# A change to a kernel

A Trainium2 kernel in Tile. Each change is traced through the code before it is run; then its result is given, and at the end why.

## The inputs

From the reference program:

~~~python
D_MODEL = 1024
BATCH = 1
SEQ = 1024
DEPTH = 1
CHUNK = 64
D_SHORT = D_MODEL
D_CONF = D_MODEL
SHORT_K = 3
CONF_K = 31
D_FF = -(-8 * D_MODEL // (3 * 256)) * 256
N_MOD = 6
EPS = 1e-6
LN_EPS = 1e-5
SPLITS = (D_SHORT, 2 * D_SHORT, 3 * D_SHORT,
          3 * D_SHORT + D_CONF, 3 * D_SHORT + 2 * D_CONF,
          3 * D_SHORT + 2 * D_CONF + D_MODEL)
D_IN = 3 * D_SHORT + 2 * D_CONF + 2 * D_MODEL
kernel_name = 'hybrid_shortconv_conformer_gated_block'
_drawn_inputs = setup_inputs
def setup_inputs(seed: int = 0) -> dict:
    key = jax.random.key(seed)
    ks = jax.random.split(key, 20)
    n = jax.random.normal
    d = D_MODEL
    return {
        'x': n(ks[0], (BATCH, SEQ, d), jnp.float32),
        'c': n(ks[1], (BATCH, d), jnp.float32),
        'w_ada': n(ks[2], (DEPTH, d, N_MOD * d), jnp.float32) * (0.5 * d ** -0.5),
        'b_ada': n(ks[3], (DEPTH, N_MOD * d), jnp.float32) * 0.02,
        'norm_mix_g': 1.0 + 0.05 * n(ks[4], (DEPTH, d), jnp.float32),
        'w_in': n(ks[5], (DEPTH, d, D_IN), jnp.float32) * d ** -0.5,
        'conv_short_w': n(ks[6], (DEPTH, SHORT_K, D_SHORT), jnp.float32) * SHORT_K ** -0.5,
        'w_short_out': n(ks[7], (DEPTH, D_SHORT, d), jnp.float32) * D_SHORT ** -0.5,
        'conv_conf_w': n(ks[8], (DEPTH, CONF_K, D_CONF), jnp.float32) * CONF_K ** -0.5,
        'conv_conf_b': n(ks[9], (DEPTH, D_CONF), jnp.float32) * 0.02,
        'conf_ln_g': 1.0 + 0.05 * n(ks[10], (DEPTH, D_CONF), jnp.float32),
        'conf_ln_b': n(ks[11], (DEPTH, D_CONF), jnp.float32) * 0.02,
        'w_conf_out': n(ks[12], (DEPTH, D_CONF, d), jnp.float32) * D_CONF ** -0.5,
        'w_o': n(ks[13], (DEPTH, d, d), jnp.float32) * d ** -0.5,
        'norm_ffn_g': 1.0 + 0.05 * n(ks[14], (DEPTH, d), jnp.float32),
        'w_ffn_in': n(ks[15], (DEPTH, d, 2 * D_FF), jnp.float32) * d ** -0.5,
        'w_ffn_out': n(ks[16], (DEPTH, D_FF, d), jnp.float32) * D_FF ** -0.5,
        'final_norm_g': 1.0 + 0.05 * n(ks[17], (d,), jnp.float32),
    }
def setup_inputs(seed=0):
    import zlib
    import numpy as np
    out = dict(_drawn_inputs(seed))
    spreads = {}
    factors = {'norm_mix_g': 3.012,
     'conv_conf_b': 25.169,
     'conf_ln_g': 46.514,
     'conf_ln_b': 64.0,
     'norm_ffn_g': 4.231}
    for name, (base, spread) in spreads.items():
        noise = np.random.default_rng([zlib.crc32(name.encode()), seed]).standard_normal(out[name].shape)
        drawn = base * np.exp(spread * noise) if base else spread * noise
        out[name] = __import__('jax').numpy.asarray(drawn.astype(out[name].dtype))
    for name, factor in factors.items():
        out[name] = (out[name] * factor).astype(out[name].dtype)
    return out
~~~

## The kernel

This version passes the check below. Parts that the changes do not touch are left out, as marked.

~~~python
from contextlib import ExitStack, contextmanager
import numpy as np
import concourse.bass as bass
import concourse.tile as tile
from concourse import mybir
from concourse._compat import with_exitstack
F32 = mybir.dt.float32
F32R = mybir.dt.float32r
AF = mybir.ActivationFunctionType
ALU = mybir.AluOpType
P = 128
D = 1024
T = 1024
H = 512
KC = D // P
DFF = 2816
FC = DFF // P
SK = 3
CK = 31
EPS = 1e-6
LN_EPS = 1e-5
V_GMIX, V_GFFN, V_GFIN, V_LNG, V_LNB, V_CB = (8 * i for i in range(6))
V_SW = 48
V_CW = V_SW + SK * KC
V_ADA = V_CW + CK * KC
NV = V_ADA + 48
ADA_ORDER = [b for k in range(KC) for b in (8 + k, k)] + list(range(16, 48))
LEAD = 7
GATES = 3
BEGUN = 2
WHOLE = 3
CLOCK = (10, 3, (5,), 9, 4)
KEPT = 3
SECOND = [*range(KC - KEPT, KC), *range(KC - KEPT)]
SQ_PARTS = (4, 2, 2)
X1_AT = 5
SUM_AT = (X1_AT + 1, 1)
AHEAD = 2
S2_AT = (2, 3, 4)
PAIRS = [
# ... lines 41 to 45 left out
CONV_FROM, CONV_DUALS = 1.0, 11.2
NORM_AT = (1, 2)
RSTD_AT = 3
LAG = 2
APART = 3
POOL_LAST = (1, 4, 7)
PRODUCTS = "1265734"
GROUPS = 3, 4, 4
FIRST = [sum(GROUPS[:g]) for g in range(len(GROUPS))]
PIECES = [(0, 512), (512, 256), (768, 256)]
LAST_PRODUCTS = "12674"
FILL = 248
@with_exitstack
def block_kernel(ctx: ExitStack, tc: tile.TileContext, x0, xT, c, vecs, ada, w_first, w_plain, w_duals,
                 w_short, w_conf, w_o, w_fi, w_fo0, w_fo1, outT):
    nc = tc.nc
    def pool(name, bufs, **kw):
        return ctx.enter_context(tc.tile_pool(name=name, bufs=bufs, **kw))
    def open_pool(name, bufs, stack=None, **kw):
        p = tc.tile_pool(name=name, bufs=bufs, reuse_waits="tile", **kw)
        return p, (stack.enter_context(p) if stack else p.__enter__())
    def close(*pools):
        for p, _ in reversed(pools):
            p.__exit__(None, None, None)
# ... lines 70 to 82 left out
    def ps_tile(name):
        return psp.tile([P, H], F32, tag="ps", name=name)
    def ps2_tile(name):
        return ps2p.tile([P, H], F32, tag="ps2", name=name)
    def hl_tile(name, dt=F32R):
        return tp.tile([P, H], dt, tag="t", name=name)
    def s_tile(name, dt=F32):
        return hl_tile(name, dt)
    def g_tile(name):
        return gsp.tile([P, H], F32, tag="gs", name=name)
    def f32(t):
        return t.bitcast(F32)
    halves = (slice(0, H), slice(H, T))
    nc.gpsimd.memset(fill.tile([P, FILL], F32, name="fill"), 0.0)
    vec = cp.tile([P, NV], F32, name="vec")
    cs = cp.tile([P, D], F32, name="cs")
    ones = cp.tile([P, P], F32, name="ones")
    nc.vector.memset(ones, 1.0)
    eps1 = cp.tile([P, 1], F32, name="eps1")
    nc.vector.memset(eps1, EPS)
    eps2 = cp.tile([P, 1], F32, name="eps2")
    nc.vector.memset(eps2, LN_EPS)
    mod = cp.tile([P, 48], F32, name="mod")
    naff1 = cp.tile([P, KC], F32, name="naff1")
    aff2 = cp.tile([P, KC], F32, name="aff2")
    ng = cp.tile([P, V_LNG], F32, name="ng")
    wsum = cp.tile([P, CK // 2 * KC], F32, name="wsum")
    def col(base, k):
        return vec[:, base + k : base + k + 1]
    def modc(i):
        return mod[:, i : i + 1]
    raws = [rawp] * 3 + [rawbp] * 2
    def raw_tile(n=1024, home=None):
        if home is None:
            raws.append(raws.pop(0))
        return (home or raws[-1]).tile([P, 1024], F32, tag="raw", name="raw")[:, :n]
    def load(src, n=1024, home=None):
        raw = raw_tile(n, home)
        with tc.issue_after(x1_load[0]) if x1_load else ExitStack():
            load.ins = nc.sync.dma_start(raw, src).ins
        return raw
    x1_load = []
    pool_los = []
    def weights(src, n=1024, after=(), lo_engine=nc.vector):
        return split_w(load(src, n), n, after, lo_engine)
    def split_w(raw, n, after=(), lo_engine=nc.vector):
        wh = whp.tile([P, 1024], F32R, tag="wh", name="wh")[:, :n]
        wl = wlp.tile([P, 1024], F32R, tag="wl", name="wl")[:, :n]
        with ExitStack() as order:
            for ins in after:
                order.enter_context(tc.issue_after(ins))
            hi = nc.scalar.copy(wh, raw)
            lo = lo_engine.tensor_tensor(wl, raw, f32(wh), ALU.subtract)
        split_w.hi, split_w.lo = hi.ins, lo.ins
        if n == T and lo_engine is nc.gpsimd:
            pool_los.append((hi.ins, lo.ins))
        return wh, wl
    def dual_units(mats, n, early=0, eng=nc.vector):
        a = {}
        def get(*blocks):
            for b in blocks:
                a[b] = load(mats[("11", "12", "21", "22").index(b)], n)
        def sums(which, after=None):
            if "1" in which:
                a["s1"] = a["22"] if early == 2 else raw_tile(n)
                eng.tensor_tensor(a["s1"], a["21"], a["22"], ALU.add)
            with tc.issue_after(after) if after else ExitStack():
                if "3" in which:
                    eng.tensor_tensor(a["21"], a["21"], a["11"], ALU.add)
                if "2" in which:
                    dual_units.ins = eng.tensor_tensor(a["11"], a["11"], a["s1"], ALU.add).ins
        def begin():
            with tc.issue_after(load.ins):
                get("21", "22")
            yield
            eng.tensor_tensor(a["22"], a["21"], a["22"], ALU.add)
            with tc.issue_after(load.ins):
                get("11")
            yield
            a["s2"] = s2p.tile([P, T], F32, tag="x1", name="s2")[:, :n]
            with tc.issue_after(mix.half_0):
                eng.tensor_tensor(a["s2"], a["11"], a["22"], ALU.add)
            yield
        def unit_begun(m):
            get(*{"1": ("11",), "2": ("12",), "5": ("21", "22"), "7": ("11", "12"), "4": ("22",)}.get(m, ()))
            if m == "5":
                sums("1")
            elif m == "7":
                sums("3")
                eng.tensor_tensor(a["12"], a["12"], a["s2"], ALU.add)
            return split_w(a[{"1": "11", "2": "12", "6": "s2", "5": "s1", "7": "21", "3": "12", "4": "22"}[m]], n, (), eng)
        def unit(m, after=None):
            if "s2" in a:
                return unit_begun(m)
            if early == 2:
                get(*{"1": ("11",), "2": ("12",), "6": ("21", "22", "11"), "3": ("12",), "4": ("22",)}.get(m, ()))
            elif early:
                get(*{"1": ("11",), "2": ("12", "21", "22", "11")}.get(m, ()))
            elif m == "1":
                get("11", "12", "21", "22")
            if m in "12":
                w = split_w(a["1" + m], n, (), eng)
                if eng is nc.gpsimd:
                    sums("13" if m == "1" else "2")
                return w
            if m == "6" and eng is not nc.gpsimd:
                sums("132", after)
            if m == "3":
                eng.tensor_tensor(a["12"], a["12"], a["11"], ALU.add)
            return split_w(a[{"6": "11", "5": "s1", "7": "21", "3": "12", "4": "22"}[m]], n, (), eng)
        return {m: (lambda *after, m=m: unit(m, *after)) for m in PRODUCTS} | {"begin": begin()}
    def apart_units(mats, eng, on_eng=PRODUCTS, after=None):
        a = {}
        def add(out, x, y):
            unit.eng.tensor_tensor(out, x, y, ALU.add)
            return out
        def get(b):
            return load(mats[("11", "12", "21", "22").index(b)])
        def unit(m):
            unit.eng = eng if m in on_eng else nc.gpsimd
            if m in "12":
                raw = get("1" + m)
            elif m == "6":
                for b in ("21", "22", "11"):
                    a[b] = get(b)
                with tc.issue_after(after()) if after else ExitStack():
                    a["s1"] = add(a["22"], a["21"], a["22"])
                    if "6" in on_eng:
                        raw = a["s2"] = add(raw_tile(), a["11"], a["s1"])
                    else:
                        a["s3"] = add(a["21"], a["21"], a["11"])
                        raw = a["s2"] = add(a["11"], a["11"], a["s1"])
            elif m == "7":
                raw = a["s3"] if "s3" in a else add(a["21"], a["21"], a["11"])
            elif m == "3":
                raw = get("12")
                add(raw, raw, a["s2"])
            else:
                raw = a["s1"] if m == "5" else get("22")
            return split_w(raw, 1024, (), unit.eng)
        return {m: (lambda m=m: unit(m)) for m in PRODUCTS}
    def added_units(mats):
        a = {}
        mat = dict(zip(("11", "12", "21", "22"), mats))
        def add(raw, b):
            nc.gpsimd.dma_start(raw, mat[b], accum_op=ALU.add)
            return raw
        def unit(m):
            if m == "6":
                a["s1"] = add(load(mat["22"]), "21")
                raw = a["s2"] = load(mat["11"])
                nc.vector.tensor_tensor(raw, raw, a["s1"], ALU.add)
            elif m == "7":
                raw = add(load(mat["21"]), "11")
            elif m == "3":
                raw = add(a["s2"], "12")
            else:
                raw = a["s1"] if m == "5" else load(mat[{"1": "11", "2": "12", "4": "22"}[m]])
            return split_w(raw, 1024)
        return {m: (lambda m=m: unit(m)) for m in PRODUCTS}
    plan = [None] * KC
    plan += [(w_plain[0], 1024)]
    n_duals = len(PAIRS) // 2
    win_units = [apart_units([w_duals[d, m] for m in range(4)], nc.vector, PRODUCTS if d == 0 else "125" if d == 1 else "12",
                             (lambda: t_split.ins) if d == 1 else None) for d in range(BEGUN + 1)]
    win_units += [dual_units([w_duals[d, m] for m in range(4)], 1024, eng=nc.gpsimd) for d in range(BEGUN + 1, n_duals)]
    win_order = [(BEGUN, m) for m in "12"] + [(d, m) for d in range(BEGUN + 1) for m in PRODUCTS[2:]]
    win_order += [(d, m) for d in range(BEGUN + 1, n_duals) for m in PRODUCTS]
    plan += [win_units[d][m] for d, m in win_order]
    ya_order = [(d, m) for m in "12" for d in range(2)] + [(d, m) for d in range(2) for m in PRODUCTS[2:]]
    ya_units = [added_units([w_short[d, m] for m in range(4)]) for d in range(2)]
    plan += [ya_units[d][m] for d, m in ya_order]
    plan += [(w[k], 1024) for w in (w_conf, w_o) for ks in (range(KC), SECOND[KEPT:]) for k in ks]
    ready = []
    def next_w(ahead=AHEAD):
        fetch(ahead + 1)
        return ready.pop(0)
    def fetch(n):
        while plan and len(ready) < n:
            unit = plan.pop(0)
            ready.append(unit() if callable(unit) else weights(*unit))
    def modulation(i, raw=None):
        if raw is None:
            raw = load(ada[i])
        else:
            nc.sync.dma_start(raw, ada[i])
        modulation_of(i, raw)
    def modulation_of(i, raw):
        b = ADA_ORDER[i]
        nc.vector.tensor_tensor_reduce(
            out=raw, in0=raw, in1=cs, scale=1.0, scalar=col(V_ADA, b),
            op0=ALU.mult, op1=ALU.add, accum_out=modc(b),
        )
    def affine(dst, k, sc, gains, g):
        nc.vector.scalar_tensor_tensor(
            out=dst[:, k : k + 1], in0=modc(sc + k), scalar=1.0, in1=gains[:, g + k : g + k + 1],
            op0=ALU.add, op1=ALU.mult,
        )
    def mm3(outs, wsl, w, xs, first, last, again=False):
        if w[1] is None:
            for ps, x in zip(outs, xs):
                mm3.ins = nc.tensor.matmul(ps, w[0][:, wsl], x, start=first, stop=last, skip_group_check=again).ins
            return
        wh, wl = w[0][:, wsl], w[1][:, wsl]
        for ps, (xh, xl) in zip(outs, xs):
            nc.tensor.matmul(ps, wh, xh, start=first, stop=False, skip_group_check=again)
            nc.tensor.matmul(ps, wh, xl, start=False, stop=False, skip_group_check=again)
        for ps, (xh, _) in zip(outs, xs):
            mm3.ins = nc.tensor.matmul(ps, wl, xh, start=False, stop=last, skip_group_check=again).ins
    def col_block(w, act, hs, name):
        outs = [ps_tile(f"{name}{h}") for h in hs]
        for k in range(KC):
            mm3(outs, slice(k * P, k * P + P), w, [act[k][h] for h in hs], k == 0, k == KC - 1)
        return outs
    def product(banks, m, t, evac=None, between=None, y_tile=ps2_tile, z_tile=ps_tile, onto=""):
        w = next_w()
        b = {"1": "x", "6": "x", "7": "x", "4": "x", "2": "y", "5": "z", "3": "z"}[m]
        n = len(t)
        for p in range(2):
            if (b, p) not in banks:
                banks[b, p] = {"x": ps_tile, "y": y_tile, "z": z_tile}[b](b)
            ps = banks[b, p]
            for k in range(n):
                c0 = (p * n + k) * P
                mm3([ps], slice(c0, c0 + P), w, [t[k]], m in "125" and m not in onto and k == 0, k == n - 1, m in "6734" + onto)
            if evac:
                evac(p, m, ps)
            if between and p == 0:
                between()
    def split(src, tile_of, name):
        hi, lo = tile_of(name + "h", dt=F32R), tile_of(name + "l", dt=F32R)
        nc.scalar.copy(hi, src)
        split.ins = nc.vector.tensor_tensor(lo, src, f32(hi), ALU.subtract).ins
        return hi, lo
    def t_pair(name):
        return hl_tile(name + "h"), hl_tile(name + "l")
    def t_split(src, hi, lo):
        t_split.act = nc.scalar.copy(hi, src).ins
        t_split.ins = nc.vector.tensor_tensor(lo, src, f32(hi), ALU.subtract).ins
    def minus(out, a, b):
        nc.vector.scalar_tensor_tensor(out=out, in0=a, scalar=-1.0, in1=b, op0=ALU.mult, op1=ALU.subtract)
    def rstd_start(ss, eps, name, n=H, tile_of=g_tile):
        r, t = tile_of(name + "r")[:, :n], tile_of(name + "t")[:, :n]
        ss = ss[:, :n]
        act = nc.scalar.activation(r, ss, AF.Abs_reciprocal_sqrt, bias=eps)
        return ss, eps, r, t, act.ins
    def rstd_end(ss, eps, r, t, exp):
        nc.vector.scalar_tensor_tensor(out=t, in0=r, scalar=-0.5, in1=r, op0=ALU.mult, op1=ALU.mult)
        nc.vector.scalar_tensor_tensor(out=t, in0=ss, scalar=eps, in1=t, op0=ALU.add, op1=ALU.mult)
        rstd_end.ins = nc.vector.scalar_tensor_tensor(out=r, in0=t, scalar=1.5, in1=r, op0=ALU.add, op1=ALU.mult).ins
        return r
    def rstd_square(begun):
        ss, eps, r, q, _ = begun
        nc.scalar.activation(q, r, AF.Square, scale=0.5 ** 0.5)
        return ss, r, q
    def rstd_negative(ss, r, q, t=None):
        t = q if t is None else t
        nc.vector.scalar_tensor_tensor(out=t, in0=ss, scalar=EPS, in1=q, op0=ALU.add, op1=ALU.mult)
        nc.vector.scalar_tensor_tensor(out=r, in0=t, scalar=1.5, in1=r, op0=ALU.subtract, op1=ALU.mult)
        return r
    def load_rsqrt(ins):
        with tc.issue_after(ins):
            act = nc.scalar.activation(cp.tile([P, 1], F32, name="rs"), ones[:, :1], AF.Abs_reciprocal_sqrt)
        load_rsqrt.ins = act.ins
    def modulate(src, r, scale, shift, name, begun=None, later=None):
        begin = nc.vector.scalar_tensor_tensor(
            out=src, in0=src if begun is None else begun, scalar=scale, in1=r, op0=ALU.mult, op1=ALU.mult
# ... lines 350 to 354 left out
        hi, lo = hl_tile(name + "h"), hl_tile(name + "l")
# ... lines 356 to 363 left out
        modulate.ins = begin.ins, act.ins, last.ins
        return hi, lo
    kept = []
    def first_w(k):
        w = next_w(min(AHEAD, KC - 1 - k))
        if k >= KC - KEPT:
            kept.append(w)
        return w
    def second_w(i):
        if i < KEPT:
            fetch(i)
            return kept.pop(0)
        return next_w()
    def first_operands(act, n=2):
        return [(second_w(i), act(i)) for i in range(n)]
    def row_blocks(act, n, name, ops, unit, joined=2, half_way=None, whole=LEAD):
        outs = [(ps_tile if o < 6 else ps2_tile)(f"{name}{o}") for o in range(n)]
        ops, first = list(ops), None
# ... lines 382 to 400 left out
    def squares_x(src, acc=None, clock=(), tile_of=g_tile):
# ... lines 402 to 411 left out
        squares_x.ins = act.ins, add.ins
        return acc
    def norm_start(acc, name, n=H, tile_of=g_tile, ss_tile=ps_tile):
        ss = ss_tile("ss")
        acc = acc if isinstance(acc, list) else [acc]
        for t in acc:
            norm_start.ins = nc.tensor.matmul(ss[:, :n], ones, t, start=t is acc[0], stop=t is acc[-1]).ins
        return rstd_start(ss, eps1, name, n, tile_of)
    u = []
    gate_dram = {(b, j): dram.tile([P, T], F32, name=f"gate_{b}{j}") for b in "ab" for j in range(KC)}
    def uc_tile(name, n=T + CK - 1, dt=F32):
        return ucp.tile([P, T + CK - 1], dt, tag="uc", name=name)[:, :n]
    def u_tile(j):
        t = uc_tile(f"u{j}")
        nc.vector.memset(t[:, : CK - 1], 0.0)
        return t
    def gate(b, j, h, ps):
        sig = g_tile("sig")
        nc.scalar.activation(sig, ps, AF.Sigmoid)
        nc.scalar.dma_start(gate_dram[b, j][:, halves[h]], sig)
    def keep_clock(ins, n, src=None, wide=False):
        t = ps2_tile("clock")
        lhs, src = (ones_r[:, :P], ones_r) if wide else (ones, ones if src is None else src[:, :P])
        for _ in range(n):
            with tc.issue_after(ins) if ins else ExitStack():
                ins = nc.tensor.matmul(t[:, : src.shape[-1]], lhs, src, start=True, stop=True).ins
        keep_clock.ins = ins
    hT = [[None, None] for _ in range(KC)]
    crow = diffp.tile([P, T + CK - 1], F32, tag="diff", name="diff")[:1, :D]
# ... lines 441 to 446 left out
    nc.scalar.activation(cp.tile([P, 1], F32, name="si"), ones[:, :1], AF.Silu)
# ... lines 448 to 463 left out
    keep_clock(keep_clock.ins, CLOCK[1], wide=True)
    acc, at = [], 0
    squares_x.ins = (load_rsqrt.ins,)
# ... lines 467 to 480 left out
    keep_clock(norm_start.ins, CLOCK[3], wide=True)
    rx_0 = rstd_square(rx_0)
    def lead_w(k):
        if k < WHOLE:
            return load(w_first[k], LEAD * P), None
        w = weights(w_first[k], LEAD * P, modulate.ins[:1])
        if k >= KC - KEPT:
            kept.append(w)
        return w
    def first_x():
        nonlocal rx_0
        ss, r, q = rx_0
        y, t = x[0, 0], s_tile("newton")
        begin = nc.vector.scalar_tensor_tensor(out=y, in0=xin[0], scalar=naff1[:, :1], in1=r, op0=ALU.mult, op1=ALU.mult)
        nc.vector.scalar_tensor_tensor(out=t, in0=ss, scalar=EPS, in1=q, op0=ALU.add, op1=ALU.mult)
        keep_clock(keep_clock.ins, 1, t)
        keep_clock(keep_clock.ins, CLOCK[4], wide=True)
        nc.vector.scalar_tensor_tensor(out=y, in0=t, scalar=1.5, in1=y, op0=ALU.subtract, op1=ALU.mult)
        act = nc.vector.tensor_scalar(y, y, modc(0), None, ALU.add)
        with tc.issue_after(act.ins):
            begin = nc.vector.scalar_tensor_tensor(out=r, in0=t, scalar=1.5, in1=r, op0=ALU.subtract, op1=ALU.mult)
        rx_0 = r
        modulate.ins = begin.ins, act.ins, begin.ins
        return y
    def act_x(k, h=0):
        nonlocal rx_0, rx_1
        if h == 0:
            with ExitStack() as after:
                after.enter_context(tc.issue_after(squares_x.ins[1] if k in (0, X1_AT + 2) else modulate.ins[0]))
                if k == X1_AT + 2:
                    x1_load.append(act_x.last)
                    after.enter_context(tc.issue_after(x1_load[0]))
                for i in range(2 * k, 2 * k + 2):
                    modulation(i, ucp.tile([P, T + CK - 1], F32, tag="uc", name="ada")[:, :D])
            affine(naff1, k, 8, ng, V_GMIX)
            x[k, 0] = s_tile(f"x{k}0")
            if k == 0:
                return first_x()
        whole = h == 0 and k < WHOLE
        with tc.issue_after(los[-2]) if len(los) > 1 else ExitStack():
            hT[k][h] = modulate(x[k, h], rx_1 if h else rx_0, naff1[:, k : k + 1], modc(k),
                                None if whole else f"h{k}{h}", None if h else xin[k], shifts if h else None)
        if h:
            los.append(modulate.ins[2])
            for _ in range(len(shifts) if len(los) == KC else 2 * (len(los) > KEPT + 1)):
                with tc.issue_after(modulate.ins[1]):
                    shifts.pop(0)()
        if h == 0:
            if k == X1_AT:
                for i in range(KC):
                    x[i, 1] = s_tile(f"x{i}1")
                    act_x.last = nc.sync.dma_start(x[i, 1], xT[i, :, halves[1]]).ins
            elif k == X1_AT + 1:
                with tc.issue_after(modulate.ins[2]), tc.issue_after(modulate.ins[1]):
                    rx_1 = squares_x([x[i, 1] for i in range(KC)])
            elif k == X1_AT + 2:
                with tc.issue_after(modulate.ins[2]):
                    rx_1 = rstd_negative(*rx_1)
            if whole:
                return x[k, 0]
        return hT[k][h]
    los, shifts = [], []
    def sum_x1():
        nonlocal rx_1
        with tc.issue_after(mm3.ins), tc.issue_after(modulate.ins[1]):
            rx_1 = rstd_square(norm_start(rx_1, "rx1", ss_tile=ps2_tile))
        return norm_start.ins
    act_x.sum = sum_x1
    def again_w(i):
        if i < KEPT:
            return kept.pop(0)
        return next_w(1 if i < KC - 2 else AHEAD)
    rx_1 = None
    KH = KC // 2
    sc = [None] * KC
    q_dram = {}
    def q_store(j):
        q_dram[j] = dram.tile([P, T], F32, name=f"q{j}")
        nc.sync.dma_start(q_dram[j], sc[j])
    def short_conv(j, p, banks):
        sc[j] = uc_tile(f"sc{j}", T)
        for h, ps in enumerate(banks):
            nc.scalar.activation(ps, p[:, h * H : (h + 1) * H], AF.Copy, scale=col(V_SW, j))
        for h, ps in enumerate(banks):
            for s in range(1, SK):
                nc.vector.scalar_tensor_tensor(
                    out=ps if s < SK - 1 else sc[j][:, halves[h]], in0=p[:, h * H + s : (h + 1) * H + s],
                    scalar=col(V_SW + s * KC, j), in1=ps, op0=ALU.mult, op1=ALU.add,
                )
    reads = []
    def plus(out, ps, b):
        plus.ins = nc.vector.tensor_tensor(out, ps, b, ALU.add).ins
    def times(out, a, b):
        plus.ins = nc.vector.tensor_tensor(out, a, b, ALU.mult).ins
    def minus_times(out, a, b):
        plus.ins = nc.vector.scalar_tensor_tensor(out=out, in0=a, scalar=-1.0, in1=b, op0=ALU.mult, op1=ALU.mult).ins
    late = []
    def run_late(ins):
        with tc.issue_after(ins):
            while late:
                late.pop(0)()
    def win_evac(d, pairs, banks):
        st = [{} for _ in pairs]
# ... lines 584 to 596 left out
        def evac(i, m, ps):
            plus.ins = None
            read(i, m, ps)
            if plus.ins:
                reads.append((d + (2 * PRODUCTS.index(m) + i + 1) / (2 * len(PRODUCTS)), plus.ins))
        def read(i, m, ps):
# ... lines 603 to 625 left out
            elif m == "3":
# ... lines 627 to 636 left out
                else:
                    late.append(lambda: nc.scalar.activation(b, b, AF.Sigmoid))
            elif kind == "u":
                nc.scalar.activation(ps, ps, AF.Sigmoid, scale=-1.0)
                times(e["b"][0], ps, e["b"][0])
            elif kind == "p":
                minus_times(e["b"][0], ps, e["b"][0])
                late.append(lambda: short_conv(j, e["p"], [banks["x", p] for p in range(2)]))
            elif kind == "q":
                minus_times(sc[j + 1][:, halves[0]], ps, sc[j + 1][:, halves[0]])
                for n in range(2):
                    q_store(j + n)
            else:
                nc.scalar.activation(e["c"][0], ps, AF.Sigmoid, scale=-1.0)
                late.append(lambda: [nc.scalar.dma_start(gate_dram[g], t) for g, t in zip((j, *rest), e["t"])])
        return evac
    plan[:KC] = [lambda k=k: weights(w_first[k][:, : GATES * P], GATES * P, [modulate.ins[0]]) for k in SECOND[KEPT:]]
    win_banks = [{} for _ in range(BEGUN)]
    begun = [win_evac(d, PAIRS[2 * d : 2 * d + 2], win_banks[d]) for d in range(BEGUN)]
    m1 = diffp.tile([P, T + CK - 1], F32, tag="diff", name="m1")
    m1 = [m1[:, s] for s in halves] + [s_tile("m1") for _ in range(2)]
    def half_way(i, ps):
        with tc.issue_after(modulate.ins[1]):
            nc.scalar.copy(m1[i], ps)
    ops = ()
    for h in range(2):
        lead = row_blocks(act_x if h == 0 else lambda i: act_x(SECOND[i], 1), GATES if h else LEAD, "lead", ops,
                          again_w if h else lead_w, 1 + h, None if h else half_way, GATES)
        if h == 0:
            ops = [(again_w(i), xs) for i, xs in ((i, act_x(SECOND[i], 1)) for i in range(3))]
        if h:
            for k in range(WHOLE):
                with tc.issue_after(modulate.ins[2]):
                    hT[k][0] = split(x[k, 0], hl_tile, f"h{k}0")
        for j, ps in enumerate(lead):
            if j < GATES:
                gate("b", j, h, ps)
            else:
                begun[(j - GATES) // 2]((j - GATES) % 2, "2", ps)
    th = {m: [None] * KH for m in PRODUCTS}
    for k in range(KH):
        (b11, b12), (b21, b22) = ((x[i, 0], x[i, 1]) for i in (k, k + KH))
        th["1"][k], th["2"][k], th["3"][k] = hT[k][0], hT[k + KH][0], hT[k + KH][1]
        nc.vector.tensor_tensor(b11, b11, b12, ALU.subtract)
        t2 = hl_tile("t2", dt=F32)
        minus(t2, b11, b22)
        minus(b21, t2, b21)
        if k == 0:
            nc.vector.tensor_tensor(b12, b22, b12, ALU.subtract)
        th["6"][k] = t_pair("t2")
        t_split(t2, *th["6"][k])
    x1_load.clear()
    for h, ps in enumerate(col_block(next_w(), hT, (0, 1), "gb")):
        gate("b", GATES, h, ps)
    fetch(AHEAD + 1)
    ring = [[ps_tile("bank") for _ in range(2)] for _ in "xyz"]
    for n, banks in enumerate(win_banks):
        banks.update({(b, p): ring[i][p] for b, i in (("x", n), ("z", 1 - n)) for p in range(2)})
    for p in range(2):
        nc.scalar.copy(win_banks[0]["x", p], m1[p])
    for m, i, h in (("5", 0, 0), ("7", 0, 1), ("4", KH, 0)):
        for k in range(KH):
            if m == "7" and k:
                nc.vector.tensor_tensor(x[k, 1], x[k + KH, 1], x[k, 1], ALU.subtract)
            th[m][k] = t_pair("t")
            t_split(x[k + i, h], *th[m][k])
    reads.append((0.0, t_split.ins))
    tq = {m: [None] * KH for m in PRODUCTS}
    b = {}
    def q_load(i, h):
        for k in range(KH):
            b[i, h, k] = g_tile("q01") if (i, h) == (0, 1) else hl_tile(f"q{i}{h}")
            nc.sync.dma_start(f32(b[i, h, k]), q_dram[k + KH * i][:, halves[h]])
    def q_split(m):
        for k in range(KH):
            if m in "123":
                src = lo = b["123".index(m) > 0, m == "3", k]
                hi = hl_tile(f"q{m}h")
            else:
                src = b[m, k]
                hi, lo = t_pair(f"q{m}")
            nc.scalar.copy(hi, f32(src))
            with tc.issue_after(reads[-1][1]):
                nc.vector.tensor_tensor(lo, f32(src), f32(hi), ALU.subtract)
            tq[m][k] = hi, lo
    def q_sum(m):
        for k in range(KH):
            b11, b12, b21, b22 = (f32(b[i, h, k]) if (i, h, k) in b else None for i in range(2) for h in range(2))
            b[m, k] = b[0, 1, k] if m == "7" else hl_tile(f"q{m}", F32)
            with tc.issue_after(reads[-1][1]):
                if m == "7":
                    nc.vector.tensor_tensor(b12, b22, b12, ALU.subtract)
                elif m == "5":
                    nc.vector.tensor_tensor(b[m, k], b11, b12, ALU.subtract)
                elif m == "6":
                    minus(b[m, k], b["5", k], b22)
# ... lines 733 to 742 left out
    cv_dram = [dram.tile([P, T], F32, name=f"cv{j}") for j in range(KC)]
    NE = (T + CK - 1) // 2
    TAPS = CK // 2 * 3 + 2
    def conv_at(j):
        return CONV_FROM + j * CONV_DUALS / KC
    def lo_at(t):
        at = 5 * (t - 1) if t < BEGUN + 1 else 5 * BEGUN + 7 * (t - BEGUN - 1)
        return pool_los[min(int(at) + 5, len(pool_los) - 1)]
    def read_at(t):
        return max((r for r in reads if r[0] <= t), key=lambda r: r[0])[1]
    def conv(j):
        eo = u[j].rearrange("p (n two) -> p n two", two=2)
        ev, od = eo[:, :, 0], eo[:, :, 1]
        diff = diffp.tile([P, T + CK - 1], F32, tag="diff", name="diff")
        d, e = diff[:, :NE], diff[:, NE : 2 * NE - 1]
        with tc.issue_after(read_at(conv_at(j))):
            nc.vector.tensor_tensor(d, ev, od, ALU.subtract)
            nc.vector.tensor_tensor(e, ev[:, 1:], od[:, : NE - 1], ALU.subtract)
        a0, a1 = ps2_tile("c0"), ps2_tile("c1")
        n = 0
        def tap(out, src, s, wt, acc):
            nonlocal n
            n += 1
            with tc.issue_after(read_at(conv_at(j + n / TAPS))):
                tap.ins = nc.vector.scalar_tensor_tensor(
                    out=out, in0=src[:, s : s + H], scalar=wt, in1=acc, op0=ALU.mult, op1=ALU.add
                ).ins
# ... lines 770 to 777 left out
            tap(eo[:, :H, 0] if s == CK // 2 else a0, d, s, col(V_CW + 2 * s * KC, j), a0)
    def add_conv(j):
        hi, lo = lo_at(conv_at(j + 1))
        with tc.issue_after(hi):
            nc.scalar.dma_start(cv_dram[j], u[j][:, :T])
        with tc.issue_after(lo):
            for h in range(2):
                nc.gpsimd.tensor_tensor(tot[h], tot[h], u[j][:, halves[h]], ALU.add)
    cv = []
    tot = [hl_tile(f"tot{h}", dt=F32) for h in range(2)]
    for t in tot:
        nc.gpsimd.memset(t, 0.0)
    def ln_mean():
        mu = []
        for h in range(2):
            mps = ps2_tile("mu")
            nc.tensor.matmul(mps, ones, tot[h], start=True, stop=True)
            mu.append(hl_tile(f"mu{h}", dt=F32))
            nc.scalar.activation(mu[h], mps, AF.Copy, scale=1.0 / D)
        return mu
    sqs = [None, None]
    def ln_square(j):
        cv.append(uc_tile(f"cv{j}", T))
        nc.sync.dma_start(cv[j], cv_dram[j])
        for h in range(2):
            nc.vector.tensor_tensor(cv[j][:, halves[h]], cv[j][:, halves[h]], mu[h], ALU.subtract)
            sq = g_tile("sq")
            nc.scalar.activation(sq, cv[j][:, halves[h]], AF.Square, scale=1.0 / 32.0)
            if j == 0:
                sqs[h] = sq
            else:
                nc.vector.tensor_tensor(sqs[h], sqs[h], sq, ALU.add)
    def ln_rstd(sqs):
        rs = []
        for h in range(2):
            var = ps2_tile("var")
            nc.tensor.matmul(var, ones, sqs[h], start=True, stop=True)
            rs.append(rstd_start(var, eps2, f"rl{h}"))
        return [rstd_end(*r) for r in rs]
    win_banks.append({(b, p): ring[i][p] for b, i in (("x", 2), ("y", 1), ("z", 0)) for p in range(2)})
    win_banks += [{(b, p): ring[(d + i) % 3][p] for i, b in enumerate("xyz") for p in range(2)}
                  for d in range(BEGUN + 1, n_duals)]
    win_evacs = begun + [win_evac(d, PAIRS[2 * d : 2 * d + 2], win_banks[d]) for d in range(BEGUN, n_duals)]
    for d, m in win_order:
        if d == n_duals - 1 and m == PRODUCTS[0]:
            q_steps.pop(0)()
        if d + 1 < BEGUN and m == PRODUCTS[-1]:
            for p in range(2):
                nc.scalar.copy(win_banks[d + 1]["x", p], m1[2 * (d + 1) + p])
        product(win_banks[d], m, th[m], win_evacs[d], onto="2")
        if d == n_duals - 1:
            q_steps.pop(0)()
    while late:
        late.pop(0)()
    zs = {}
    def act_b(k, h):
        z = cv[k][:, halves[h]]
        with ExitStack() as order:
            if len(ma) > 2 * KC:
                order.enter_context(tc.issue_after(ma["ins"]))
            nc.vector.tensor_tensor(z, z, rl[h], ALU.mult)
        nc.scalar.activation(z, z, AF.Silu, bias=col(V_LNB, k), scale=col(V_LNG, k))
        zs[k, h] = split(z, s_tile, "zs")
    def load_b(i):
        loaded.append((i, load(ada[i])))
        if len(loaded) > 1:
            with tc.issue_after(split.ins):
                modulation_of(*loaded.pop(0))
    order_b = [(k, 0) for k in range(KC)] + [(k, 1) for k in SECOND]
    def next_b(i):
        if i + 1 < 2 * KC:
            act_b(*order_b[i + 1])
        load_b(16 + i)
        return zs[order_b[i]]
# ... lines 852 to 858 left out
        def out(i, row, h, op, ps):
            j = 4 * d + 2 * i + row
            ga = g_tile("ga")
            nc.sync.dma_start(ga, gate_dram["a", j][:, halves[h]])
            ma[j, h] = s_tile(f"ma{j}{h}")
            op(ma[j, h], ps, ga)
            ma["ins"] = plus.ins
# ... lines 866 to 889 left out
        product(ya_banks[d], m, tq[m], ya_evacs[d], onto="2")
# ... lines 891 to 900 left out
    def join(o, h, g):
        nc.vector.tensor_tensor(g, g, ma[o, h], ALU.add)
        mg[o][h] = split(g, hl_tile, f"mg{o}{h}")
# ... lines 904 to 919 left out
    x1_dram = [dram.tile([P, T], F32, name=f"x1_dram{j}") for j in range(KC)]
    def mix(i, h):
# ... lines 922 to 925 left out
        if h == 0:
            x1[j] = ucp.tile([P, T + CK - 1], F32, tag="uc", name=f"x1{j}")[:, :T]
# ... lines 928 to 939 left out
    def h2_of(k, h, r2, hi_lo=None):
        t = x1[k][:, halves[h]]
        nc.vector.scalar_tensor_tensor(out=t, in0=t, scalar=aff2[:, k : k + 1], in1=r2, op0=ALU.mult, op1=ALU.mult)
        if hi_lo:
            hi, lo = hi_lo
            nc.scalar.activation(hi, t, AF.Identity, bias=modc(24 + k))
            nc.vector.scalar_tensor_tensor(
                out=lo, in0=t, scalar=modc(24 + k), in1=f32(hi), op0=ALU.add, op1=ALU.subtract
            )
        nc.scalar.activation(t, t, AF.Identity, bias=modc(24 + k))
        return t
    ts = {m: [None] * (KC // 2) for m in PRODUCTS}
    def norm_2_first():
        r2 = rstd_end(*norm_start(sums[0], "r2"))
        for k in range(KC):
            ts["12"[k // KH]][k % KH] = hl = t_pair(f"h2{k}")
            h2_of(k, 0, r2, hl)
    t2 = []
    def norm_2_half(k, r2):
        h2_of(k, 1, r2)
        b22 = h2_of(k + KH, 1, r2)
        b11, b12 = (x1[k][:, s] for s in halves)
        nc.vector.tensor_tensor(b11, b11, b12, ALU.subtract)
        t2.append(hl_tile("t2", dt=F32))
        minus(t2[k], b11, b22)
        ts["6"][k] = t_pair("t2")
        t_split(t2[k], *ts["6"][k])
# ... lines 967 to 981 left out
        norm_2_sums.ins = t_split.ins
    N_IN = FC // 2
    EARLY = [2, 2, 1] + [0] * (N_IN - 3)
# ... lines 985 to 1020 left out
    def in_tile(d, m):
        if m == "1" or (m == "6" if d == 0 else m == "5" and d > 1):
            return g_tile("g" + m)
        return hl_tile("g" + m, dt=F32) if d == 0 else gip.tile([P, H], F32, tag="g", name="g" + m)
    first_4 = []
    @contextmanager
    def behind(d, *what):
        with ExitStack() as order:
            if d == 0:
                for ins in what:
                    order.enter_context(tc.issue_after(ins))
            yield
    def in_evac(d):
        def evac(p, m, ps):
# ... lines 1035 to 1053 left out
            else:
                t = gip.tile([P, H], F32, tag="g", name="g4")
# ... lines 1056 to 1061 left out
    def store(key, src):
        hid_dram[key] = dram.tile([P, T], F32R, name="hid" + "_".join(map(str, key)))
        if key[0] == N_IN - 1:
            hl = t_pair("hid")
            t_split(src, *hl)
            for t, s in zip(hl, halves):
                nc.gpsimd.dma_start(hid_dram[key][:, s], t)
            return
        s = stagep.tile([P, T], F32R, tag="stage", name="stage")
        t_split(src, s[:, :H], s[:, H:])
        nc.gpsimd.dma_start(hid_dram[key], s)
    def hid_set(d):
# ... lines 1074 to 1077 left out
        t2 = gip.tile([P, H], F32, tag="g", name="t2")
# ... lines 1079 to 1089 left out
    def t_load(key):
        hl = t_pair("t")
        for t, s in zip(hl, halves):
            nc.gpsimd.dma_start(t, hid_dram[key][:, s])
        return hl
    to = {}
    def group_load(g, m):
        to[g, m] = [t_load((FIRST[g] + i, m)) for i in range(GROUPS[g])]
    def in_product(d, m, between=None):
        late = EARLY[d] == 1
        if late and m == "2":
            for p in range(2):
                in_evac(d)(p, "1", in_banks[d]["x", p])
        product(in_banks[d], m, ts[m], None if late and m == "1" else in_evac(d), between,
                z_tile=ps2_tile if d in (0, 2) else ps_tile)
        if d == N_IN - 1:
            group_load(0, m)
    ss = ps_tile("ss")
    r2 = None
    def norm_2_start():
        nonlocal r2
        r2 = norm_start(sums[1], "r2", ss_tile=lambda name: ss)
# ... lines 1112 to 1116 left out
    for i, (d, m) in enumerate(in_order[5:]):
# ... lines 1118 to 1130 left out
        if m == PRODUCTS[-1]:
            if 2 <= d < 6:
                with tc.issue_after(in_evac.ins):
                    for b in range(40 + 2 * (d - 2), 42 + 2 * (d - 2)):
                        modulation(b, x1aps[b % 2].tile([P, T], F32, tag="x1", name="ada"))
# ... lines 1136 to 1140 left out
            if d == N_IN - 2:
                close(phase_2.pop())
                x1bp = open_pool("x1b", 3, side="right", stack=ctx)[1]
                x1 = {j: (x1aps[j] if j < 2 else x1bp).tile([P, T], F32, tag="x1", name=f"x1{j}") for j in (0, 1, 4, 5, 2)}
# ... lines 1145 to 1148 left out
    ng2 = cp.tile([P, KC], F32, name="ng2")
    nc.vector.tensor_scalar(ng2, mod[:, 40:48], -1.0, None, ALU.mult)
    def last_loads():
        close(*phase_2)
        x1cp = open_pool("x1c", 3, stack=ctx)[1]
        for j in (3, 6, 7):
            x1[j] = x1cp.tile([P, T], F32, tag="x1", name=f"x1{j}")
            nc.gpsimd.dma_start(x1[j], x1_dram[j])
    def out_evac(d):
        def evac(p, m, ps):
            low = m in "574"
            j = 2 * d + p + 4 * low
            dst = x1[j][:, halves[m in "6537"]]
            nc.vector.scalar_tensor_tensor(
                out=dst, in0=ps, scalar=ng2[:, j : j + 1] if low else modc(40 + j), in1=dst, op0=ALU.mult, op1=ALU.add
            )
        return evac
    def last_units(mats, first):
        a, homes = {}, dict(zip(("11", "12", "21", "22"), (rawp, rawbp, rawp, rawp) if first else (rawap, rawp, rawp, rawp)))
        def add(out, x, y):
            nc.vector.tensor_tensor(out, x, y, ALU.add)
        def unit(m):
            if m == "1":
                for i, (b, home) in enumerate(homes.items()):
                    a[b] = load(mats[i], home=home)
            if m == "6":
                if not first:
                    split_5()
                a["s1"] = raw_tile(home=rawbp)
                add(a["s1"], a["21"], a["22"])
                add(a["21"], a["21"], a["11"])
                add(a["11"], a["11"], a["s1"])
            w = split_w(a[{"1": "11", "2": "12", "6": "11", "7": "21", "4": "22", "5": "s1", "3": "12"}[m]], 1024)
            if m == "6":
                add(a["12"], a["12"], a["11"])
            return w
        return {m: (lambda m=m: unit(m)) for m in PRODUCTS} | {"a": a}
    def split_5():
        for p in range(2):
            w5.append(t_pair("w5"))
            t_split(last[0]["a"]["s1"][:, p * H : (p + 1) * H], *w5[p])
    w5 = []
    FINAL = len(GROUPS) - 1
# ... lines 1192 to 1212 left out
    LAST = len(PIECES) - 1
    def wide_tile(name):
        return hl_tile(name, dt=F32)
    def on_pool(i, j):
        return i < LAST or j in POOL_LAST
    def piece_done(i, j):
        nonlocal norm, acc
        at, n = PIECES[i]
# ... lines 1221 to 1241 left out
    def last_evac(d, i):
        at, n = PIECES[i]
        def evac(p, m, ps):
            low = m in "574"
            j = 2 * d + p + 4 * low
            dst = x1[j][:, slice(at, at + n) if i else halves[m in "67"]]
            last_evac.ins = nc.vector.scalar_tensor_tensor(
                out=dst, in0=ps, scalar=ng2[:, j : j + 1] if low else modc(40 + j), in1=dst, op0=ALU.mult, op1=ALU.add
            ).ins
            if m in "2453":
                piece_done(i, j)
        return evac
    def piece_product(banks, d, m, i):
        at, n = PIECES[i]
# ... lines 1256 to 1266 left out
    def piece_sum(i, j):
        with tc.issue_after(last_evac.ins):
            nc.vector.tensor_tensor(sqs[0], sqs[0], sqs[j], ALU.add)
    def piece_scale(i, rf):
        at, n = PIECES[i]
# ... lines 1272 to 1289 left out
    def piece_norm(i, parts):
        n = PIECES[i][1]
        ss, r, q = (t[:, :n] for t in (ps_tile("ss"), wide_tile("rf"), wide_tile("rq")))
        for part in parts:
            nc.tensor.matmul(ss, ones, part, start=part is parts[0], stop=part is parts[-1])
        rstd_start(ss, eps1, "rf", n, lambda name: r)
        nc.scalar.activation(q, r, AF.Square, scale=0.5 ** 0.5)
        return ss, r, q
    def piece_rstd(i, ss, r, q):
        n = PIECES[i][1]
        t = ps2_tile("rft")[:, :n]
        nc.vector.scalar_tensor_tensor(out=t, in0=ss, scalar=EPS, in1=q, op0=ALU.add, op1=ALU.mult)
        out = ps2_tile("rf")[:, :n] if i == LAST else r
        nc.vector.scalar_tensor_tensor(out=out, in0=t, scalar=1.5, in1=r, op0=ALU.subtract, op1=ALU.mult)
        return out
# ... lines 1305 to 1318 left out
def _chunks(v):
    return v.reshape(-1, P).T
def _cols(w, blocks):
    w = w.reshape(KC, P, -1, P).transpose(2, 1, 0, 3)
    return np.ascontiguousarray(w[blocks]).reshape(len(blocks), P, KC * P)
def _duals(w, rows, ks):
    w = w.reshape(w.shape[0] // P, P, -1, P)
    n = len(rows[0]) // 2
    return np.stack([
        w[list(k)][:, :, list(r)].reshape(len(k), P, n, 2, P).transpose(2, 1, 3, 0, 4).reshape(n, P, -1)
        for r in rows for k in ks
    ], axis=1)
def kernel(**inputs):
# ... lines 1332 to 1343 left out
    at = {"u": lambda m: (vc[m], gl[m]), "p": lambda m: (cc[m], vs[m]), "q": lambda m: (bs[m], bs[m + 1]),
          "g": lambda *gs: [(ga if b == "a" else gb)[m] for b, m in gs]}
# ... lines 1346 to 1348 left out
    def out_duals(g):
        ks = [range(2 * FIRST[g] + n, 2 * (FIRST[g] + GROUPS[g]), 2) for n in range(2)]
        return _duals(w_fo, [range(4), range(4, 8)], ks)
# ... lines 1352 to 1369 left out
    for name, a in arrays.items():
        feeds[f"in_{name}"] = np.ascontiguousarray(a)
        args.append(nc.dram_tensor(f"in_{name}", a.shape, F32, kind="ExternalInput").ap())
    args.append(nc.dram_tensor("outT", (KC, P, T), F32, kind="ExternalOutput").ap())
# ... lines 1374 to 1379 left out
~~~

## The check

Each version is built for the chip and then run in the instruction-level simulator with its race detector on. The run must end, and the outputs must be finite and agree with the reference within bounds. A version can fail by a data race, a semaphore race, a deadlock, NaN or inf, wrong values, a read of memory that it has not written, or a refusal by the build. The simulator fills memory that was never written with NaN and refuses most reads of bytes that still belong to an earlier tile. Tile gives a tile its slot at its first write; tiles of one tag take their slots in the order in which the code first writes them, while other ready work may be reordered; a deadlock over slots is found when the kernel is built.

## Change 1, to the kernel above

~~~diff
--- before.py
+++ after.py
@@ -211,7 +211,8 @@
                         raw = a["s2"] = add(raw_tile(), a["11"], a["s1"])
                     else:
                         a["s3"] = add(a["21"], a["21"], a["11"])
-                        raw = a["s2"] = add(a["11"], a["11"], a["s1"])
+                        with tc.issue_after(split_w.lo):
+                            raw = a["s2"] = add(a["11"], a["11"], a["s1"])
             elif m == "7":
                 raw = a["s3"] if "s3" in a else add(a["21"], a["21"], a["11"])
             elif m == "3":
@@ -241,7 +242,7 @@
             return split_w(raw, 1024)
         return {m: (lambda m=m: unit(m)) for m in PRODUCTS}
     plan = [None] * KC
-    plan += [(w_plain[0], 1024)]
+    plan += [lambda: weights(w_plain[0], 1024, [modulate.ins[1]])]
     n_duals = len(PAIRS) // 2
     win_units = [apart_units([w_duals[d, m] for m in range(4)], nc.vector, PRODUCTS if d == 0 else "125" if d == 1 else "12",
                              (lambda: t_split.ins) if d == 1 else None) for d in range(BEGUN + 1)]
@@ -311,7 +312,7 @@
                 between()
     def split(src, tile_of, name):
         hi, lo = tile_of(name + "h", dt=F32R), tile_of(name + "l", dt=F32R)
-        nc.scalar.copy(hi, src)
+        split.act = nc.scalar.copy(hi, src).ins
         split.ins = nc.vector.tensor_tensor(lo, src, f32(hi), ALU.subtract).ins
         return hi, lo
     def t_pair(name):
@@ -522,9 +523,6 @@
                                 None if whole else f"h{k}{h}", None if h else xin[k], shifts if h else None)
         if h:
             los.append(modulate.ins[2])
-            for _ in range(len(shifts) if len(los) == KC else 2 * (len(los) > KEPT + 1)):
-                with tc.issue_after(modulate.ins[1]):
-                    shifts.pop(0)()
         if h == 0:
             if k == X1_AT:
                 for i in range(KC):
@@ -549,7 +547,7 @@
     def again_w(i):
         if i < KEPT:
             return kept.pop(0)
-        return next_w(1 if i < KC - 2 else AHEAD)
+        return next_w(1 if i < KC - 1 else 0)
     rx_1 = None
     KH = KC // 2
     sc = [None] * KC
@@ -654,7 +652,8 @@
     win_banks = [{} for _ in range(BEGUN)]
     begun = [win_evac(d, PAIRS[2 * d : 2 * d + 2], win_banks[d]) for d in range(BEGUN)]
     m1 = diffp.tile([P, T + CK - 1], F32, tag="diff", name="m1")
-    m1 = [m1[:, s] for s in halves] + [s_tile("m1") for _ in range(2)]
+    m1_b = uc_tile("m1", T)
+    m1 = [m[:, s] for m in (m1, m1_b) for s in halves]
     def half_way(i, ps):
         with tc.issue_after(modulate.ins[1]):
             nc.scalar.copy(m1[i], ps)
@@ -665,16 +664,22 @@
         if h == 0:
             ops = [(again_w(i), xs) for i, xs in ((i, act_x(SECOND[i], 1)) for i in range(3))]
         if h:
+            fetch(1)
             for k in range(WHOLE):
                 with tc.issue_after(modulate.ins[2]):
                     hT[k][0] = split(x[k, 0], hl_tile, f"h{k}0")
+            fetch(AHEAD + 1)
         for j, ps in enumerate(lead):
             if j < GATES:
-                gate("b", j, h, ps)
+                with tc.issue_after(split.act) if h else ExitStack():
+                    gate("b", j, h, ps)
             else:
                 begun[(j - GATES) // 2]((j - GATES) % 2, "2", ps)
     th = {m: [None] * KH for m in PRODUCTS}
     for k in range(KH):
+        with tc.issue_after(modulate.ins[1]):
+            for i in (k, k + KH):
+                shifts[SECOND.index(i)]()
         (b11, b12), (b21, b22) = ((x[i, 0], x[i, 1]) for i in (k, k + KH))
         th["1"][k], th["2"][k], th["3"][k] = hT[k][0], hT[k + KH][0], hT[k + KH][1]
         nc.vector.tensor_tensor(b11, b11, b12, ALU.subtract)
@@ -692,15 +697,16 @@
     ring = [[ps_tile("bank") for _ in range(2)] for _ in "xyz"]
     for n, banks in enumerate(win_banks):
         banks.update({(b, p): ring[i][p] for b, i in (("x", n), ("z", 1 - n)) for p in range(2)})
-    for p in range(2):
-        nc.scalar.copy(win_banks[0]["x", p], m1[p])
-    for m, i, h in (("5", 0, 0), ("7", 0, 1), ("4", KH, 0)):
-        for k in range(KH):
-            if m == "7" and k:
-                nc.vector.tensor_tensor(x[k, 1], x[k + KH, 1], x[k, 1], ALU.subtract)
-            th[m][k] = t_pair("t")
-            t_split(x[k + i, h], *th[m][k])
-    reads.append((0.0, t_split.ins))
+    def more_operands():
+        for p in range(2):
+            nc.scalar.copy(win_banks[0]["x", p], m1[p])
+        for m, i, h in (("5", 0, 0), ("7", 0, 1), ("4", KH, 0)):
+            for k in range(KH):
+                if m == "7" and k:
+                    nc.vector.tensor_tensor(x[k, 1], x[k + KH, 1], x[k, 1], ALU.subtract)
+                th[m][k] = t_pair("t")
+                t_split(x[k + i, h], *th[m][k])
+        reads.append((0.0, t_split.ins))
     tq = {m: [None] * KH for m in PRODUCTS}
     b = {}
     def q_load(i, h):
@@ -784,9 +790,7 @@
             for h in range(2):
                 nc.gpsimd.tensor_tensor(tot[h], tot[h], u[j][:, halves[h]], ALU.add)
     cv = []
-    tot = [hl_tile(f"tot{h}", dt=F32) for h in range(2)]
-    for t in tot:
-        nc.gpsimd.memset(t, 0.0)
+    tot = []
     def ln_mean():
         mu = []
         for h in range(2):
@@ -824,7 +828,13 @@
         if d + 1 < BEGUN and m == PRODUCTS[-1]:
             for p in range(2):
                 nc.scalar.copy(win_banks[d + 1]["x", p], m1[2 * (d + 1) + p])
-        product(win_banks[d], m, th[m], win_evacs[d], onto="2")
+        with tc.issue_after(mm3.ins) if (d, m) == (0, "6") else ExitStack():
+            product(win_banks[d], m, th[m], win_evacs[d], onto="2")
+        if (d, m) == win_order[0]:
+            more_operands()
+            for h in range(2):
+                tot.append(hl_tile(f"tot{h}", dt=F32))
+                nc.gpsimd.memset(tot[h], 0.0)
         if d == n_duals - 1:
             q_steps.pop(0)()
     while late:
~~~

### Trace

1. The diff, in order.
 - `apart_units`, unit "6": the `s2` add goes under `tc.issue_after(split_w.lo)`.
 - `plan`: `w_plain[0]` becomes a lambda with `after=[modulate.ins[1]]`; tags "raw", "wh", "wl".
 - `split`: also records `split.act`.
 - `act_x`: the loop that popped `shifts` at h=1 is removed.
 - `again_w`: look-ahead is 1 for i < 7, then 0.
 - `m1`: two [P,512] tiles of tag "t" become one tile of tag "uc".
 - After the lead: `fetch(1)`, the splits of `x[0..2, 0]`, `fetch(3)`, then gates at h=1 ordered after `split.act`.
 - `th` loop: runs `shifts[SECOND.index(i)]()` for i in (k, k+4).
 - `more_operands()` and the `tot` memsets move behind the first entry of `win_order`; product (0,"6") is ordered after `mm3.ins`.

2. `split_w.lo` edge. "6" reaches the else branch only where "6" is not in `on_eng`: d=1 and d=2, with `unit.eng` = gpsimd. For (1,"6") the previous unit is (0,"4"), whose lo is on vector, so the edge touches no gpsimd add. For (2,"6") the previous unit is (1,"4"), lo on gpsimd. Could that lo wait on the `s2` add? It reads its own raw and wh, and its wl slot is freed by earlier products. The edge points backward; closed.

3. Weight order. `plan[:KC]` is replaced by five lambdas for `SECOND[3:]`. Calls i=0..2 pop `kept`. Then i=3 does `fetch(2)` (#1, #2) and pops #1; i=4 fetches #3, pops #2; i=5 fetches #4, pops #3; i=6 fetches #5, pops #4; i=7 does `fetch(1)` with #5 already ready and pops it. `ready` is empty. `fetch(1)` then gives `w_plain`, and `fetch(3)` gives (2,"1") and (2,"2"). `col_block(next_w())` pops `w_plain`, and the later `fetch(AHEAD + 1)` adds (0,"6"). Products pop (2,"1"), (2,"2"), (0,"6"), matching `win_order`. Every weight meets its own product, and at most three sit in `ready`, as with `AHEAD`.

4. The lambda reads `modulate.ins[1]` when fetched, after the last `act_x`, so it exists. `callable(unit)` sends it to `unit()`, which returns a (wh, wl) pair. Closed.

5. Does every deferred shift run once, before its result is used? `modulate` is partly left out, so the body of a shift is unseen. The old counts were: nothing up to four calls, 2 each at `len(los)` 5, 6, 7, and the remainder at 8; eight calls with one shift each fit, leaving 2 at the end. `SECOND` = [5,6,7,0,1,2,3,4], and `act_x(SECOND[i], 1)` is called in that order, so the shift of block i sits at `SECOND.index(i)`: block 0 at 3, block 4 at 7. For k=0 shifts 3 and 7 run, for k=3 blocks 3 and 7 at 6 and 2. All eight run.

6. Readers of `x[i, 1]` after modulation: `b12` and `b22` in the same trip, after the shifts, and later `x[k + KH, 1]` and `x[k, 1]` in `more_operands`. `col_block` reads only `hT`, written earlier by the modulation and the splits. Nothing reads an unshifted `x[i, 1]` in between. Closed on the one-per-call count.

7. `m1`. The comprehension yields `m1[:, 0:512]`, `m1[:, 512:1024]` and the same two of `m1_b`, four entries of [P,512]. `half_way` writes them; entries 0 and 1 are read in `more_operands`, 2 and 3 at (0,"4"), where `m1[2 * (d + 1) + p]` with d=0 gives 2 and 3. Both are fp32 in SBUF, copied into PSUM by ScalarE; the Trainium skill's PSUM page allows a 4-byte ScalarE write there. Closed.

8. Could `m1_b` starve tag "uc"? It holds a slot from the lead to (0,"4"). The pool size is left out, but eight `cv` tiles, and later eight `x1` tiles, are live together, so eight slots are implied. Once the first half of the lead is over, the "ada" tiles have been consumed by their modulations, and only tiles of duals 0 to 2 are wanted, six column pairs. `win_evac` and `read` are partly left out, so the exact number is not formed; no printed line shows a full pool.

9. Tag "t". Before the change x (16), `hT` (32), two `m1` tiles and four `th["6"]` pairs (8) make 58; now 56 with an unchanged pool. The order of later first writes stays: the 24 tiles of "5", "7", "4", then two `tot`. Does product (2,"1") need any of them? It reads `th["1"]`, which is `hT[k][0]`, already set. So nothing ahead of `more_operands` waits for it; closed with slack.

10. Gates after `split.act`: the last split copies `x[2, 0]` into an `hT` tile. It needs x and a "t" slot (16 + 26 + 6 = 48 live), and no lead bank. So the gates, which free the lead banks, wait on work that does not wait on them.

11. PSUM ring. First writes used to begin with `ring[0]` (the `m1` copies); now product (2,"1") writes `ring[2]` first with start=True, and `ring[0]` follows. (0,"6") accumulates onto `ring[0]` with start=False, so the written-bits matter: the Trainium skill says an engine write neither sets nor clears them, and a matmul without the flag adds only where the bit is set. Could a reordered slot have clear bits? The first six lead outputs are `ps_tile`s written by full 512-column matmuls, and the printed narrow `keep_clock` writes go to tag "ps2". The "ps" banks keep their bits set whichever tile lands on them.

12. Aliases: `ring[1]` is y of dual 2, z of dual 0 and x of dual 1, `ring[0]` is x of dual 0 and z of duals 1 and 2. (2,"1") and (2,"2") still precede (0,"6"), and (0,"5") still follows the read of (2,"2"). The edge to `mm3.ins` holds (0,"6") behind (2,"2") on TensorE.

13. `reads` now gets (0.0, ...) after the evacuation of (2,"1"). `read_at` needs some entry ≤ t; `conv_at(0)` is 1.0, and the 0.0 entry is appended before product (2,"2"). `tot` is filled at the same place, and `add_conv` follows a finished conv of `u[j]`, whose sigmoid factor comes from later products. The unit's `t_split.ins` exists from the `th` loop. Closed.

14. Weighing: no step leads to a failure. All new edges point to instructions already traced, and Tile derives the data waits. The riskiest new access is the accumulation onto `ring[0]` after the changed first-write order; the full-width lead matmuls close it. The uc slot count behind left-out lines is the remaining doubt, and a deadlock the likeliest failure there. The forecast is a pass.

Verdict before the run: it passes the check (chance of passing: 82 in 100).

### Result

The version passed the check.

## Why change 1 passed

A near version deadlocked:

~~~text
DeadlockException: Deadlock detected!
Tile tl_958 (needed by I-960, InstTensorTensor from kernel.py::322) is waiting for a slot of tag 't' of pool 't' (bufs=58); all of that tag's slots are held by h00h_720, h00l_721, h10h_724, h10l_725, h20h_728, h20l_729, h30h_301, h30l_302, h40h_342, h40l_343, h41h_692, h41l_693, h50h_362, h50l_363, h51h_549, h51l_550, h60h_444, h60l_445, h61h_554, h61l_555, h70h_514, h70l_515, h71h_559, h71l_560, t2h_760, t2h_770, t2h_780, t2h_790, t2l_761, t2l_771, t2l_781, t2l_791, th_910, th_914, th_918, th_922, th_926, th_931, th_936, th_941, th_945, th_949, th_953, th_957, tl_911, tl_915, tl_919, tl_923,  [cut]
[cut]
~~~

From that version to this one:

~~~diff
--- before.py
+++ after.py
@@ -791,7 +791,5 @@
                 nc.gpsimd.tensor_tensor(tot[h], tot[h], u[j][:, halves[h]], ALU.add)
     cv = []
-    tot = [hl_tile(f"tot{h}", dt=F32) for h in range(2)]
-    for t in tot:
-        nc.gpsimd.memset(t, 0.0)
+    tot = []
     def ln_mean():
         mu = []
@@ -835,4 +833,7 @@
         if (d, m) == win_order[0]:
             more_operands()
+            for h in range(2):
+                tot.append(hl_tile(f"tot{h}", dt=F32))
+                nc.gpsimd.memset(tot[h], 0.0)
         if d == n_duals - 1:
             q_steps.pop(0)()
~~~

The place where it could break is tag 't' at the last split of `more_operands`. The near version's message gives the pool as `bufs=58`, a size the printed kernel leaves out.

Recounted there: 12 h pairs (24), the four "6" pairs (8), 12 th and 11 tl make 55. The source of that last split, `x[7, 0]`, is still held, because the waiting subtract reads it: 56. In the near version the two `tot` tiles were written by the memsets before the product loop, ahead of `more_operands` in code order. That makes 58, so `tl_958` finds no slot. `x[7, 0]` frees only after that subtract, `tot` only after `ln_mean`, and the pairs only after later products. The message's list is cut after four of the tl names: the other seven tl follow from the twelve th, since in code order each tl is first written before the next th, and the x and two tot holders are read from the code; none of these ten is shown.

In the passing version `tot.append(hl_tile(f"tot{h}", dt=F32))` stands after `more_operands()`. By then x is released: 24 + 8 + 24 + 2 = 58, exactly full. The starting kernel also wrote `tot` after those splits.

The rule, that same-tag tiles take slots at first write in code order, comes from the stated check; the slot count comes from the message. Nothing reaches a chip.

The trace in hindsight. Step 9 decided it: "the 24 tiles of "5", "7", "4", then two `tot`" is the order that holds. Its "closed with slack" is false: with `tot` the tag reaches 58 of 58. Its sum of 56 describes the `th` loop, not the later peak, and is right there only by cancellation: it omits the plain `t2` tile and still counts `x[4, 1]`, whose last reader is in the k = 0 trip, so the last trip holds 15 + 32 + 8 + 1 = 56.

Steps 5 and 11 lean on the left-out `modulate` and `row_blocks`, and step 8 infers eight "uc" slots without the pool line. The pass settles for the simulator the uc, shift and `ring[0]` doubts. Step 14 ranked uc as the deadlock risk; the near version's message names 't'.

To carry over. When tile writes are deferred into a later call, list every same-tag tile whose first write now precedes them, and count the slots at the last deferred write, including the source it still reads.
